# A change to a kernel

A Trainium2 kernel in Tile. Each change is traced through the code before it is run; then its result is given, and at the end why.

## The inputs

From the reference program:

~~~python
D_MODEL = 1024
BATCH = 1
SEQ = 256
DEPTH = 2
HEAD_DIM = 64
NSA_HEADS = 8
NSA_KV_GROUPS = 2
NSA_CMP_BLOCK = 32
NSA_CMP_STRIDE = 16
NSA_CMP_HIDDEN = 128
NSA_SEL_BLOCK = 64
NSA_TOP_N = 16
NSA_WINDOW = 512
MOBA_HEADS = 8
MOBA_BLOCK = 256
MOBA_TOP_K = 3
GLA_HEADS = 4
GLA_DK = D_MODEL // (2 * GLA_HEADS)
GLA_DV = D_MODEL // GLA_HEADS
GLA_GATE_RANK = 16
GLA_TAU = 16.0
GLA_CHUNK = 64
Q_BLOCK = 32
LN_EPS = 1e-5
DEEPNORM_ALPHA = (2.0 * DEPTH) ** 0.25
DEEPNORM_BETA = (8.0 * DEPTH) ** -0.25
NEG = -1e30
FORCE_BONUS = 1e4
NSA_W = NSA_HEADS * HEAD_DIM
NSA_KV_W = NSA_KV_GROUPS * HEAD_DIM
MOBA_W = MOBA_HEADS * HEAD_DIM
MIX_W = NSA_W + MOBA_W
EVEN_SPLITS = (NSA_W, 6 * NSA_KV_W, 3 * NSA_HEADS, NSA_W, MOBA_W, MOBA_W, MOBA_W, MOBA_W)
EVEN_IN = sum(EVEN_SPLITS)
ODD_SPLITS = (GLA_HEADS * GLA_DK, GLA_HEADS * GLA_DK, GLA_HEADS * GLA_DV, GLA_GATE_RANK, GLA_HEADS * GLA_DV)
ODD_IN = sum(ODD_SPLITS)
kernel_name = "nsa_moba_gla_deepnorm_hybrid"
def setup_inputs(seed: int = 0) -> dict:
    key = jax.random.key(seed)
    ks = jax.random.split(key, 16)
    NE = (DEPTH + 1) // 2
    NO = DEPTH // 2
    f32 = jnp.float32
    def nrm(k, shape, scale):
        return jax.random.normal(k, shape, f32) * scale
    L, hd, HID = NSA_CMP_BLOCK, HEAD_DIM, NSA_CMP_HIDDEN
    return {
        "x": jax.random.normal(ks[0], (BATCH, SEQ, D_MODEL), f32),
        "ev_w_in": nrm(ks[1], (NE, D_MODEL, EVEN_IN), D_MODEL ** -0.5),
        "ev_cmp_pos": nrm(ks[2], (NE, 2, L, hd), 0.02),
        "ev_cmp_w1": nrm(ks[3], (NE, 2, L * hd, HID), (L * hd) ** -0.5),
        "ev_cmp_b1": nrm(ks[4], (NE, 2, HID), 0.01),
        "ev_cmp_w2": nrm(ks[5], (NE, 2, HID, hd), HID ** -0.5),
        "ev_w_out": nrm(ks[6], (NE, MIX_W, D_MODEL), DEEPNORM_BETA * MIX_W ** -0.5),
        "ev_ln_g": 1.0 + nrm(ks[7], (NE, D_MODEL), 0.01),
        "ev_ln_b": nrm(ks[8], (NE, D_MODEL), 0.01),
        "od_w_in": nrm(ks[9], (NO, D_MODEL, ODD_IN), D_MODEL ** -0.5),
        "od_gate_w2": nrm(ks[10], (NO, GLA_GATE_RANK, GLA_HEADS * GLA_DK), GLA_GATE_RANK ** -0.5),
        "od_gate_b": nrm(ks[11], (NO, GLA_HEADS * GLA_DK), 0.1),
        "od_gn_g": 1.0 + nrm(ks[12], (NO, GLA_HEADS * GLA_DV), 0.01),
        "od_w_out": nrm(ks[13], (NO, GLA_HEADS * GLA_DV, D_MODEL), DEEPNORM_BETA * (GLA_HEADS * GLA_DV) ** -0.5),
        "od_ln_g": 1.0 + nrm(ks[14], (NO, D_MODEL), 0.01),
        "od_ln_b": nrm(ks[15], (NO, D_MODEL), 0.01),
    }
def setup_inputs(seed=0):
    import zlib
    import numpy as np
    out = dict(_drawn_inputs(seed))
    spreads = {}
    factors = {'ev_cmp_pos': 31.076,
     'ev_cmp_b1': 60.023,
     'ev_ln_g': 15.048,
     'ev_ln_b': 33.942,
     'od_gate_w2': 2.695,
     'od_gate_b': 6.244,
     'od_gn_g': 200.0,
     'od_ln_g': 189.898,
     'od_ln_b': 189.284}
    for name, (base, spread) in spreads.items():
        noise = np.random.default_rng([zlib.crc32(name.encode()), seed]).standard_normal(out[name].shape)
        drawn = base * np.exp(spread * noise) if base else spread * noise
        out[name] = __import__('jax').numpy.asarray(drawn.astype(out[name].dtype))
    for name, factor in factors.items():
        out[name] = (out[name] * factor).astype(out[name].dtype)
    return out
~~~

## The kernel

This version passes the check below. Parts that the changes do not touch are left out, as marked.

~~~python
from contextlib import ExitStack
import concourse.bass as bass
import concourse.tile as tile
from concourse import mybir
from concourse.masks import make_identity
F32 = mybir.dt.float32
F32R = mybir.dt.float32r
BF16 = mybir.dt.bfloat16
I8 = mybir.dt.int8
AF = mybir.ActivationFunctionType
ALU = mybir.AluOpType
AX = mybir.AxisListType
P = 128
D = 1024
S = 256
KC = D // P
NC = S // P
HD = 64
NH = 8
# ... lines 20 to 29 stand in the diff
BANKS = {'d': 3, 's': 2, 't': 2, 'o': 1}
ALPHA = 4.0 ** 0.25
EPS = 1e-5
TAU = 16.0
GH = 4
DV = 256
BIG = 1e30
def build(tc, I, out):
    nc = tc.nc
    V = nc.vector
    A = nc.scalar
    G = nc.gpsimd
    T = nc.tensor
    ENG = {"V": V, "G": G}
    uid = [0]
    def nm(s):
        uid[0] += 1
        return f"{s}_{uid[0]}"
    with ExitStack() as ctx:
        def pool(name, bufs=1, stack=ctx, **kw):
            return stack.enter_context(tc.tile_pool(name=name, bufs=bufs, **kw))
        cp = pool("cp")
# ... lines 52 to 55 left out
        def bank(tag):
            return ps.tile([P, 512], F32, tag=tag, bufs=BANKS[tag], name=nm(tag))
        def split_psum(hi, lo, src):
            A.copy(hi, src)
            V.tensor_sub(lo, src, hi.bitcast(F32))
        def cols(w, *parts):
            def pieces(half):
                out = []
                off = 0
                for c0, n in parts:
                    out.append((lambda r, o=off, n=n: r[:, :, o:o + n], w[:, 4 * half:4 * half + 4, c0:c0 + n]))
                    off += n
                return out
            return pieces
# ... lines 70 to 73 left out
        def add_w(pieces, n, paired=False, fine=False):
            plan.append((pieces, n, paired, fine))
            return len(plan) - 1
# ... lines 77 to 110 left out
        def weights(i, ahead=2):
            top = min(2 * len(plan), 2 * i + 2 + ahead)
            while len(loaded) < top:
                while len(raws) < min(2 * len(plan), len(loaded) + 5):
                    raws.append(load_w(*divmod(len(raws), 2)))
                loaded.append(split_w(*divmod(len(loaded), 2), raws[len(loaded)]))
            return loaded[2 * i:2 * i + 2]
# ... lines 118 to 120 left out
        def denseB(o, w, i, xt):
            xh, xl = xt
            s = slice(i * P, (i + 1) * P)
            terms = []
            for k in range(KC):
                wh, wl = (t[:, k % KH_, s] for t in w[k // KH_])
                terms += [(wh, xh[:, k]), (wh, xl[:, k]), (wl, xh[:, k])]
            products(o, terms)
        def denseA(o, w, c, xt):
            s = slice(c * P, (c + 1) * P)
            terms = []
            for k in range(KC):
                wh, wl = (t[:, k % KH_] for t in w[k // KH_])
                xh, xl = (t[:, k, s] for t in xt)
                terms += [(xh, wh), (xh, wl), (xl, wh)]
            products(o, terms)
# ... lines 137 to 139 left out
        def transpose_rows(src, c, xt, hs_=(0, 1), tag="t"):
            for h in hs_:
                pt = bank(tag)
# ... lines 143 to 149 left out
        def load_x(q, t, h, n):
            xd = I["x"][0].rearrange("(c p) d -> p c d", p=P)
            for c in range(NC):
                q.dma_start(t[c][:, h * n:(h + 1) * n], xd[:, c, h * n:(h + 1) * n])
        idle = cp.tile([P, 512], BF16, tag="lng", name="idle")
# ... lines 155 to 162 left out
        def new_x():
            return [cp.tile([P, D], F32, tag=f"x{c}", name=nm("x")) for c in range(NC)]
        x = new_x()
        load_x(nc.sync, x, 0, D // 2)
        ident = cp.tile([P, P], F32, name="ident")
# ... lines 168 to 171 left out
        lnb = {}
        def load_ln(which):
            for n in ("g", "b"):
                t = cp.tile([P, D], F32, tag="ln" + n, name=nm("ln" + n))
                nc.sync.dma_start(t, I[f"{which}_ln_{n}"].broadcast_to([P, D]))
                lnb[which, n] = t
        class LayerNorm:
            def __init__(self, xv, c, which):
                self.x, self.c, self.w = xv[c], c, which
                self.st = cp.tile([P, 4, 6], F32, tag="lnst", bufs=2, name=nm("lnst"))
# ... lines 182 to 186 left out
            def finish(self, dst):
# ... lines 188 to 193 left out
                if dst is None:
# ... lines 195 to 198 left out
                    G.tensor_tensor(x[:, sl], x[:, sl], b[:, sl], ALU.add)
                    for sl in qs[:3]:
                        V.scalar_tensor_tensor(x[:, sl], x[:, sl], mv[:, 0:1], g[:, sl], ALU.subtract, ALU.mult)
                        V.scalar_tensor_tensor(x[:, sl], x[:, sl], rs[:, 0:1], b[:, sl], ALU.mult, ALU.add)
                    return
                V.tensor_scalar(rs[:, 1:2], mv[:, 0:1], -1.0, None, ALU.mult)
                for sl in qs[:2]:
                    A.activation(x[:, sl], x[:, sl], AF.Identity, bias=rs[:, 1:2])
                    G.tensor_tensor(x[:, sl], x[:, sl], g[:, sl], ALU.mult)
                for sl in qs[2:]:
                    V.scalar_tensor_tensor(x[:, sl], x[:, sl], mv[:, 0:1], g[:, sl], ALU.subtract, ALU.mult)
                for sl in qs[2:] + qs[:2]:
                    V.scalar_tensor_tensor(x[:, sl], x[:, sl], rs[:, 0:1], b[:, sl], ALU.mult, ALU.add)
                    nc.sync.dma_start(dst[:, self.c, sl], x[:, sl])
        We = I["ev_w_in"][0].rearrange("(k p) n -> p k n", p=P)
        Wo = I["ev_w_out"][0]
        WoN = Wo[0:512].rearrange("(g t d) n -> g d t n", g=2, t=4)
        WoM = Wo[512:1024].rearrange("(k p) n -> p k n", p=P)
# ... lines 217 to 229 stand in the diff
            elif kind == "z":
                i_mix[step] = add_w(cols(We, (3352 + 256 * (j - 2), 256)), 256)
        i_eo = []
        for j in range(4):
            cs = slice(256 * j, 256 * j + 256)
            i_eo.append(add_w(lambda half, cs=cs: [(lambda r: r, WoM[:, :, cs])] if half else
                              [(lambda r, g=g: r[g * HD:(g + 1) * HD], WoN[g][:, :, cs]) for g in range(2)], 256))
        vt = lambda j: add_w(cols(Wd, (1024 + 260 * j, 260)), 260)
        i_gv = {j: vt(j) for j in (3, 0, 1)}
        i_gq, i_gk = [], []
        for j in range(2):
            i_gq.append(add_w(cols(Wd, (256 * j, 256)), 256))
            i_gk.append(add_w(cols(Wd, (512 + 256 * j, 256)), 256))
        i_gv[2] = vt(2)
        i_gz = [add_w(cols(Wd, (2064 + 256 * j, 256)), 256) for j in range(4)]
        i_oo = [add_w(cols(WoO, (256 * j, 256)), 256) for j in range(4)]
        raws.append(load_w(0, 0))
        load_x(nc.sync, x, 1, D // 2)
# ... lines 248 to 255 stand in the diff
        G.iota(distc, pattern=[[P, NC], [-16, 16]], base=-31, channel_multiplier=1,
               allow_small_or_imprecise_dtypes=True)
        ahead = cm.tile([P, S], F32, tag="kT2_1", name="ahead")
        b8 = ep.tile([P, NH, S], BF16, name="b8")
        V.tensor_scalar(ahead, dist, 0.0, 8.0 * BIG, ALU.min, ALU.mult)
        V.scalar_tensor_tensor(dist, dist, -4.0, ahead, ALU.mult, ALU.add)
        for h in range(NH):
            V.tensor_scalar(b8[:, h], dist, 2.0 ** -h, None, ALU.mult)
        aheadc = cm.tile([P, NC, 16], F32, name="aheadc")
        bc8 = ep.tile([P, NC, 4, 2, 16], F32, name="bc8")
        seen = ep.tile([P, NC], F32, name="seen")
        V.tensor_scalar(seen, distc[:, :, 0], 0.0, None, ALU.is_ge)
        V.tensor_scalar(aheadc, distc, 0.0, 8.0 * BIG, ALU.min, ALU.mult)
        V.scalar_tensor_tensor(distc, distc, -4.0, aheadc, ALU.mult, ALU.add)
        for t in range(4):
            for g in range(2):
                G.tensor_scalar(bc8[:, :, t, g, :], distc, 2.0 ** -(4 * g + t), None, ALU.mult)
        xt = new_xt()
        with tc.manual_schedule(engines={nc.tensor.engine, nc.scalar.engine, nc.vector.engine}):
# ... lines 275 to 285 left out
            loaded.append(split_w(0, 0, raws[0]))
            warm(1)
            for c in range(NC):
                if c == 1:
                    first((0, 1), False)
                transpose_rows(x[c], c, xt, (1,), "s")
            loaded.append(split_w(0, 1, raws[1]))
            first((0, 1), True)
            for k in range(2, KC, 2):
                first((k, k + 1), False)
                first((k, k + 1), True)
        halves = (slice(0, HD), slice(HD, P))
        def products2(outs, terms):
            for n, (a, b) in enumerate(terms):
                for g, o in enumerate(outs):
                    T.matmul(o, a[halves[g]], b[halves[g]], start=(n == 0), stop=(n == len(terms) - 1))
        KH = ep.tile([P, 2, S], F32R, name="KH")
        KL = ep.tile([P, 2, S], F32R, name="KL")
# ... lines 304 to 318 stand in the diff
        nc.sync.dma_start(rows[32:34, :], I["ev_cmp_b1"][0])
        nc.sync.dma_start(rows[34:42, :], I["od_gn_g"][0].rearrange("(a p) -> a p", p=P))
# ... lines 321 to 341 stand in the diff
                for r in range(2):
                    A.copy(kT2[r * HD:(r + 1) * HD, g, :], pv[g * HD:(g + 1) * HD, r, :])
            s = cm.tile([P, 16, 2, 16], F32, name=f"st{k}")
            G.memset(s[:, :, :, NCMP:], 0.0)
            pos = cst[:, 16 * k:16 * k + 16]
            for g in range(2):
                for u in range(2):
                    src = kT2[:, g, 8 * u:8 * u + 120].rearrange("p (n m) -> p m n", m=8)
# ... lines 350 to 470 stand in the diff
                    vs = slice(b * P + g * HD, b * P + (g + 1) * HD)
                    T.matmul(po[g * HD:(g + 1) * HD, P:S], Vn[:, 1, vs], pts[g][:, 2, b, :], start=False, stop=False,
                             tile_position=(0, g * HD), skip_group_check=True)
            for b in range(2):
                for g in range(2):
                    vs = slice(b * P + g * HD, b * P + (g + 1) * HD)
# ... lines 477 to 510 stand in the diff
        osb = {}
        def keep_o(k, po):
# ... lines 513 to 549 stand in the diff
        def level_mask(li):
            m = cp.tile([P, P], F32, tag="mask", name=nm("mask"))
            mc = cp.tile([P, 32], F32, tag="maskc", name=nm("maskc"))
            if li == 6:
                V.tensor_reduce(diag, ident.rearrange("p (a n) -> p n a", n=32), AX.X, ALU.add)
                return
            tc.keep_in_program_order(G.memset(m, 1.0))
            if li == 5:
                v = m.rearrange("p (n s) -> p n s", s=32)
                G.affine_select(v, v, [[-32, 4], [0, 32]], ALU.is_ge, 0.0, base=0, channel_multiplier=1)
                G.affine_select(m, m, [[1, P]], ALU.is_gt, 0.0, base=0, channel_multiplier=-1)
                G.affine_select(v, v, [[32, 4], [0, 32]], ALU.is_ge, 0.0, base=31, channel_multiplier=-1)
                V.tensor_reduce(mc, m.rearrange("p (a n) -> p n a", n=32), AX.X, ALU.add)
                V.tensor_copy(upper, mc)
                return
            s = 1 << li
            n = P // (2 * s)
            for q in range(2):
                v = m.rearrange("p (n two s) -> p n two s", two=2, s=s)[:, :, 1 - q, :]
                G.affine_select(v, v, [[-2 * s, n], [0, s]], ALU.is_ge, 0.0, base=-s * q, channel_multiplier=1)
# ... lines 570 to 591 stand in the diff
            pd = bank("d")
            denseA(pd[:, :256], w, c, mt)
            ln.piece(pd[:, :256], slice(256 * j, 256 * j + 256))
        def out_proj(i_w, mt, which, dst, after):
            lns = [LayerNorm(x, c, which) for c in range(NC)]
            ws = []
            for j in range(4):
                ws.append(weights(i_w[j], AHEAD_O[j]))
                out_piece(lns[0], ws[j], j, 0, mt)
                if j == 0:
                    out_piece(lns[1], ws[j], j, 1, mt)
            lns[0].finish(dst)
# ... lines 604 to 606 left out
            lns[1].finish(dst)
            after(1)
        out_proj(i_eo, mx, "ev", None, lambda c: transpose_rows(x[c], c, x1t))
        op = pool("op", reuse_waits="tile")
        ob = pool("ob", 2, reuse_waits="tile")
# ... lines 612 to 619 left out
        gwh = ob.tile([P, 512], F32R, tag="mb", name="gwh")
        gwl = ob.tile([P, 512], F32R, tag="mb", name="gwl")
# ... lines 622 to 626 left out
        def v_tile(j, c, ahead):
            pd = bank("d")
# ... lines 629 to 633 left out
        with tc.high_priority():
            pt = bank("t")
# ... lines 636 to 664 left out
                t = cp.tile([P, D], F32, tag="lng" if i == 1 else "lnb", name=nm("dd"))
# ... lines 666 to 694 left out
        def level(s, dd):
# ... lines 696 to 698 left out
            mb_ = ob.tile([P, GH, P], F32, tag="mb", name=nm("mb"))
# ... lines 700 to 714 left out
            if s <= 16:
                for h in range(GH):
                    for j in range(4):
                        js = slice(32 * j, 32 * j + 32)
                        T.matmul(pa[js, 32 * h:32 * h + 32], ma[:, h, js], mb_[:, h, js], start=True, stop=True,
                                 tile_position=(0, 32 * j))
                li = s.bit_length() - 1
# ... lines 722 to 725 left out
            for h in range(GH):
# ... lines 727 to 729 left out
                for a in (0, 64):
                    rows, other = slice(a, a + 64), (64 - a if s == 64 else a)
                    cols_ = slice(other, other + 64)
                    T.matmul(pv[rows, h, cols_], ma[:, h, rows], mb_[:, h, cols_], start=True, stop=True,
                             tile_position=(0, a))
# ... lines 735 to 745 left out
        for j in range(2):
            for i in range(2):
                pd = bank("d")
                denseB(pd[:, :S], weights(i_gq[j]), i, x1t)
                A.activation(gq[:, 2 * j + i], pd[:, :S], AF.Copy, scale=float(P) ** -0.5)
            for i in range(2):
                pd = bank("d")
# ... lines 753 to 755 left out
        for c in range(NC):
            for h in range(GH):
                for j in range(4):
                    js = slice(32 * j, 32 * j + 32)
                    cs = slice(c * P + 32 * j, c * P + 32 * j + 32)
                    o = (c * GH + h) * 32
                    T.matmul(pa[js, o:o + 32], gk[:, h, cs], gq[:, h, cs], start=True, stop=True,
                             tile_position=(0, 32 * j))
# ... lines 764 to 768 left out
        for i, s in enumerate(steps):
# ... lines 770 to 772 left out
            if s == 32:
                pt = bank("t")
# ... lines 775 to 791 left out
        for c in range(NC):
            po = [bank("o"), bank("s")] if c == 0 else [bank("s"), bank("o")]
            outs = [po[h // 2][:, (h % 2) * DV:(h % 2 + 1) * DV] for h in range(GH)]
            for h, o in enumerate(outs):
                vs = slice(h * DV, (h + 1) * DV)
# ... lines 797 to 808 left out
        for j in range(4):
            js = slice(256 * j, 256 * j + 256)
            for c in range(NC):
                pd = bank("d")
                denseA(pd[:, :256], weights(i_gz[j]), c, x1t)
                th = ob.tile([P, 256], F32, tag="tho", bufs=4, name=nm("tho"))
                A.activation(th, pd[:, :256], AF.Tanh, scale=0.5)
                V.scalar_tensor_tensor(th, th, 1.0, pd[:, :256], ALU.add, ALU.mult)
                V.tensor_tensor(gon[:, c, js], gon[:, c, js], th, ALU.mult)
                pt = bank("t")
                ts_ = slice(c * P, (c + 1) * P)
                ks = (2 * j, 2 * j + 1)
                for i, k in enumerate(ks):
                    T.transpose(pt[:, i * P:(i + 1) * P], gon[:, c, k * P:(k + 1) * P], ident)
                for i, k in enumerate(ks):
                    A.activation(m2t[0][:, k, ts_], pt[:, i * P:(i + 1) * P], AF.Copy, scale=gnh[:, k:k + 1])
                for i, k in enumerate(ks):
                    V.scalar_tensor_tensor(m2t[1][:, k, ts_], pt[:, i * P:(i + 1) * P], gnh[:, k:k + 1],
                                           m2t[0][:, k, ts_].bitcast(F32), ALU.mult, ALU.subtract)
        load_ln("od")
        outd = out[0].rearrange("(c p) d -> p c d", p=P)
        out_proj(i_oo, m2t, "od", outd, lambda c: None)
_INS = ["x", "ev_w_in", "ev_cmp_pos", "ev_cmp_w1", "ev_cmp_b1", "ev_cmp_w2", "ev_w_out", "ev_ln_g", "ev_ln_b",
        "od_w_in", "od_gate_w2", "od_gate_b", "od_gn_g", "od_w_out", "od_ln_g", "od_ln_b"]
def kernel(**inputs):
# ... lines 834 to 840 stand in the diff
        arrays[name] = a
        I[name] = nc.dram_tensor(name, a.shape, mybir.dt.from_np(a.dtype), kind="ExternalInput").ap()
    out = nc.dram_tensor("out", (1, S, D), F32, kind="ExternalOutput").ap()
    with tile.TileContext(nc, schedule_with_timeline_sim=True) as tc:
        build(tc, I, out)
    r = run_bass_kernel_spmd(nc, [arrays], core_ids=[0])
    return r.results[0]["out"]
~~~

## The check

Each version is built for the chip and then run in the instruction-level simulator with its race detector on. The run must end, and the outputs must be finite and agree with the reference within bounds. A version can fail by a data race, a semaphore race, a deadlock, NaN or inf, wrong values, a read of memory that it has not written, or a refusal by the build. The simulator fills memory that was never written with NaN and refuses most reads of bytes that still belong to an earlier tile. Tile gives a tile its slot at its first write; tiles of one tag take their slots in the order in which the code first writes them, while other ready work may be reordered; a deadlock over slots is found when the kernel is built.

## Change 1, to the kernel above

~~~diff
--- before.py
+++ after.py
@@ -20,10 +20,13 @@
 NCMP = 15
 WMAX = 280
 AHEAD_O = (2, 2, 1, 5)
-SEQ = 'n0 v0 k0 n1 q0 v1 p1 p0 n2 k1 q1 z0 n3 p2 p3 z1 z2 z3'
-X_AT = 16
+SEQ = """Q0.0 Q0.1 C0.0 N0a C0.1 N0b V0.0 w V0.1 h N0c Q1.0 N0d g Q1.1 N1a v0.0 s N1b v0.1 t k0.0 N1c k0.1 N1d u N2a
+q0.0 N0e N2b q0.1 N1e M0a v1.0 N2c M1a v1.1 N2d k1.0 M0c N3a k1.1 M1c N2e N3b q1.0 M0e q1.1 M1e M2a z0.0 N3c M3a
+z0.1 N3d z1.0 M2c N3e z1.1 M3c z2.0 M2e z2.1 M3e z3.0 z3.1"""
+W1_AT = "Q0.0"
+LN_AT = "v0.0"
+X_AT = "z3.1"
 MK_BUFS = 2
-TH_OWN = 1
 LO_ON = ("VVVV VVVG VVVG VGGG VGGG VGVV VVVG VVVG VVGG VVVV VVVG VGVG VVVG VVGG VVGG VVVV VVVG VVVG "
          "VGVG VGGG VVVG VVVG VGGG VVGG VGGG VGVV VGVG VVVV VVVG VVVG VVVV VVVG VVVV VVVG VGGG").split()
 LEVEL_ON = "G--G VVVG GVVV GVVG GVGG VVVG GVGG VVVV".split()
@@ -217,13 +220,18 @@
         Wd = I["od_w_in"][0].rearrange("(k p) n -> p k n", p=P)
         WoO = I["od_w_out"][0].rearrange("(k p) n -> p k n", p=P)
         i_k = add_w(cols(We, (768, 128), (1024, 128)), 256, fine=True)
-        i_q = [add_w(cols(We, (128 * j, 128), (256 + 128 * j, 128)), 256, True) for j in range(2)]
-        i_cmp = add_w(cols(We, (512, 256)), 256)
-        i_v = add_w(cols(We, (896, 128), (1152, 152)), 280)
         i_mix = {}
         for step in SEQ.split():
-            kind, j = step[0], int(step[1])
-            if kind in "qkv":
+            if step[-2:] != ".0":
+                continue
+            kind, j, step = step[0], int(step[1]), step[:2]
+            if kind == "Q":
+                i_mix[step] = add_w(cols(We, (128 * j, 128), (256 + 128 * j, 128)), 256, True)
+            elif kind == "C":
+                i_mix[step] = add_w(cols(We, (512, 256)), 256)
+            elif kind == "V":
+                i_mix[step] = add_w(cols(We, (896, 128), (1152, 152)), 280)
+            elif kind in "qkv":
                 i_mix[step] = add_w(cols(We, ({"q": 1816, "k": 2328, "v": 2840}[kind] + 256 * j, 256)), 256)
             elif kind == "z" and j < 2:
                 i_mix[step] = add_w(cols(We, (1304 + 128 * j, 128), (1560 + 128 * j, 128)), 256, True)
@@ -248,8 +256,8 @@
         raws.append(load_w(0, 1))
         ev = ExitStack()
         ep = pool("ep", stack=ev, reuse_waits="tile")
-        cm_stack = ExitStack()
-        cm = pool("cm", stack=cm_stack)
+        cm = pool("cm", stack=ev)
+        eb = pool("eb", 2, stack=ev, reuse_waits="tile")
         dist = cm.tile([P, S], F32, tag="kT2_0", name="dist")
         G.iota(dist, pattern=[[-1, S]], base=P, channel_multiplier=1, allow_small_or_imprecise_dtypes=True)
         distc = cm.tile([P, NC, 16], F32, name="distc")
@@ -304,15 +312,6 @@
         weights(i_k)
         for i, pd in enumerate(pks):
             split_psum(KH[:, i], KL[:, i], pd[:, :S])
-        Q = []
-        for j in range(2):
-            for i in range(2):
-                pd = bank("d")
-                denseB(pd[:, :S], weights(i_q[j]), i, xt)
-                q = [ep.tile([P, S], F32R, name=f"Q{n}{2 * j + i}") for n in "hl"]
-                split_psum(*q, pd[:, :S])
-                Q.append(q)
-        weights(i_cmp)
         rows = cp.tile([42, P], F32, name="rows")
         for k in range(2):
             nc.sync.dma_start(rows[16 * k:16 * k + 16, :], I["ev_cmp_pos"][0, k].rearrange("(m r) d -> m (r d)", r=2))
@@ -321,21 +320,32 @@
         w2 = cm.tile([P, 2, 2, HD], F32, name="w2")
         for k in range(2):
             nc.sync.dma_start(w2[:, :, k, :], I["ev_cmp_w2"][0].rearrange("k h d -> h k d"))
-        w1 = []
+        w1 = {}
         for k in range(2):
-            t = cm.tile([P, 16, P], F32, name=f"w1_{k}")
-            nc.sync.dma_start(t, I["ev_cmp_w1"][0, k].rearrange("(m p) h -> p m h", p=P))
-            w1.append(t)
+            for u in range(2):
+                t = cp.tile([P, 8, P], F32, tag=("x0", "x1", "lng", "lnb")[2 * k + u], name=f"w1_{k}{u}")
+                w1[k, u] = t
+        def load_w1():
+            for (k, u), t in w1.items():
+                nc.sync.dma_start(t, I["ev_cmp_w1"][0, k].rearrange("(m p) h -> p m h", p=P)[:, 8 * u:8 * u + 8])
         cst = cp.tile([P, 42], F32, name="cst")
-        pt = bank("t")
-        T.transpose(pt[:, :42], rows, ident[:42, :42])
-        V.tensor_copy(cst, pt[:, :42])
         b1h = cm.tile([P, 2], F32, name="b1h")
-        V.tensor_scalar(b1h, cst[:, 32:34], 0.5, None, ALU.mult)
+        Q = []
+        def queries(j, i):
+            pd = bank("d")
+            denseB(pd[:, :S], weights(i_mix[f"Q{j}"]), i, xt)
+            q = [ep.tile([P, S], F32R, name=f"Q{n}{2 * j + i}") for n in "hl"]
+            split_psum(*q, pd[:, :S])
+            Q.append(q)
         st = []
-        for k in range(2):
+        def cmp_rows(j, k):
             pd = bank("d")
-            denseB(pd[:, :S], weights(i_cmp), k, xt)
+            denseB(pd[:, :S], weights(i_mix["C0"]), k, xt)
+            if k == 0:
+                pt = bank("t")
+                T.transpose(pt[:, :42], rows, ident[:42, :42])
+                V.tensor_copy(cst, pt[:, :42])
+                V.tensor_scalar(b1h, cst[:, 32:34], 0.5, None, ALU.mult)
             kT2 = cm.tile([P, 2, P], F32, tag=f"kT2_{k}", name=f"kT2_{k}")
             pv = pd[:, :S].rearrange("p (u r) -> p r u", r=2)
             for g in range(2):
@@ -350,121 +360,138 @@
                     V.tensor_tensor(s[:, 8 * u:8 * u + 8, g, :NCMP], src,
                                     pos[:, 8 * u:8 * u + 8, None].to_broadcast([P, 8, NCMP]), ALU.add)
             st.append(s)
-        pc = bank("t")
-        for m in range(16):
+        cmp = {}
+        def cmp_w():
+            pc = bank("t")
+            for m in range(16):
+                for k in range(2):
+                    j = 2 * k + m % 2
+                    T.matmul(pc[32 * j:32 * j + 32, :P], st[k][:, m].rearrange("p g n -> p (g n)"),
+                             w1[k, m // 8][:, m % 8], start=(m < 2), stop=(m >= 14), tile_position=(0, 32 * j))
+            cmp["part"] = part = cm.tile([P, P], F32, name="part")
+            V.tensor_copy(part, pc[:, :P])
+            cmp["fold"] = fold = cm.tile([P, 2, 32], F32, name="fold")
+            iv = ident.rearrange("p (k r n) -> p k r n", k=2, r=2)
+            G.tensor_tensor(fold, iv[:, :, 0, :], iv[:, :, 1, :], ALU.add)
+        def cmp_h():
+            ph = bank("t")
+            T.matmul(ph[:, :64], cmp["part"], cmp["fold"].rearrange("p k n -> p (k n)"), start=True, stop=True)
+            cmp["hid"] = hid = cm.tile([P, 2, 32], F32, name="hid")
+            hth = cm.tile([P, 2, 32], F32, tag="kT2_0", name="hth")
+            hu = cm.tile([P, 2, 32], F32, name="hu")
             for k in range(2):
-                j = 2 * k + m % 2
-                T.matmul(pc[32 * j:32 * j + 32, :P], st[k][:, m].rearrange("p g n -> p (g n)"), w1[k][:, m],
-                         start=(m < 2), stop=(m >= 14), tile_position=(0, 32 * j))
-        part = cm.tile([P, P], F32, name="part")
-        V.tensor_copy(part, pc[:, :P])
-        fold = cm.tile([P, 2, 32], F32, name="fold")
-        iv = ident.rearrange("p (k r n) -> p k r n", k=2, r=2)
-        G.tensor_tensor(fold, iv[:, :, 0, :], iv[:, :, 1, :], ALU.add)
-        ph = bank("t")
-        T.matmul(ph[:, :64], part, fold.rearrange("p k n -> p (k n)"), start=True, stop=True)
-        hid = cm.tile([P, 2, 32], F32, name="hid")
-        hth = cm.tile([P, 2, 32], F32, tag="kT2_0", name="hth")
-        hu = cm.tile([P, 2, 32], F32, name="hu")
-        for k in range(2):
-            A.activation(hth[:, k], ph[:, 32 * k:32 * k + 32], AF.Tanh, bias=b1h[:, k:k + 1], scale=0.5)
-            V.tensor_scalar(hu[:, k], ph[:, 32 * k:32 * k + 32], cst[:, 32 + k:33 + k], None, ALU.add)
-        V.scalar_tensor_tensor(hid, hth, 1.0, hu, ALU.add, ALU.mult)
-        pk = bank("t")
-        T.matmul(pk[:, :32], w2[:, 0].rearrange("p a d -> p (a d)"), hid[:, 0], start=True, stop=True)
-        kcf = ep.tile([P, 2, 16], F32, name="kcf")
-        G.memset(kcf, 0.0)
-        for g in range(2):
-            V.tensor_scalar(kcf[halves[g], g], pk[halves[g], 16 * g:16 * g + 16], 0.5, None, ALU.mult)
-        mb = cm.tile([P, NH], F32, name="mb")
-        V.tensor_reduce(mb, ident.rearrange("p (a n) -> p a n", n=16), AX.X, ALU.add)
-        V.tensor_scalar(mb, mb, 0.5, None, ALU.mult)
-        hrep = cm.tile([P, 4, 32], F32, name="hrep")
-        V.tensor_copy(hrep, hid[:, 1:2, :].to_broadcast([P, 4, 32]))
-        pvv = bank("t")
-        T.matmul(pvv[:, :HD], hrep.rearrange("p a n -> p (a n)"), w2[:, 1, 0], start=True, stop=True)
-        vblk = ep.tile([P, NH, HD], F32, name="vblk")
-        V.tensor_tensor(vblk, pvv[:, None, :HD].to_broadcast([P, NH, HD]), mb[:, :, None].to_broadcast([P, NH, HD]),
-                        ALU.mult)
-        cm_stack.close()
-        eb = pool("eb", 2, stack=ev, reuse_waits="tile")
+                A.activation(hth[:, k], ph[:, 32 * k:32 * k + 32], AF.Tanh, bias=b1h[:, k:k + 1], scale=0.5)
+                V.tensor_scalar(hu[:, k], ph[:, 32 * k:32 * k + 32], cst[:, 32 + k:33 + k], None, ALU.add)
+            V.scalar_tensor_tensor(hid, hth, 1.0, hu, ALU.add, ALU.mult)
+            cmp["hrep"] = hrep = cm.tile([P, 4, 32], F32, name="hrep")
+            V.tensor_copy(hrep, hid[:, 1:2, :].to_broadcast([P, 4, 32]))
+        def cmp_g():
+            pk = bank("t")
+            T.matmul(pk[:, :32], w2[:, 0].rearrange("p a d -> p (a d)"), cmp["hid"][:, 0], start=True, stop=True)
+            kcf = cmp["kcf"] = ep.tile([P, 2, 16], F32, name="kcf")
+            G.memset(kcf, 0.0)
+            for g in range(2):
+                V.tensor_scalar(kcf[halves[g], g], pk[halves[g], 16 * g:16 * g + 16], 0.5, None, ALU.mult)
+            mb = cm.tile([P, NH], F32, name="mb")
+            V.tensor_reduce(mb, ident.rearrange("p (a n) -> p a n", n=16), AX.X, ALU.add)
+            V.tensor_scalar(mb, mb, 0.5, None, ALU.mult)
+            pvv = bank("t")
+            T.matmul(pvv[:, :HD], cmp["hrep"].rearrange("p a n -> p (a n)"), w2[:, 1, 0], start=True, stop=True)
+            vblk = cmp["vblk"] = ep.tile([P, NH, HD], F32, name="vblk")
+            V.tensor_tensor(vblk, pvv[:, None, :HD].to_broadcast([P, NH, HD]),
+                            mb[:, :, None].to_broadcast([P, NH, HD]), ALU.mult)
         Vn = ep.tile([P, NC, 256], F32, name="Vn")
         sig = ep.tile([P, NC, NH, 3], F32, name="sig")
-        for c in range(NC):
+        def values(j, c):
             pd = bank("d")
-            denseA(pd[:, :280], weights(i_v), c, xt)
+            denseA(pd[:, :280], weights(i_mix["V0"]), c, xt)
             V.tensor_copy(Vn[:, c], pd[:, :256])
             A.activation(sig[:, c], pd[:, 256:280].rearrange("p (h b) -> p h b", b=3), AF.Exp, scale=-1.0)
-        V.tensor_scalar(sig, sig, 1.0, None, ALU.add)
-        V.reciprocal(sig, sig)
-        psT = bank("t")
-        for n in range(2):
-            for t in range(4):
-                T.matmul(psT[32 * t:32 * t + 32, :S], kcf.rearrange("p g n -> p (g n)"),
-                         Q[t][n].bitcast(F32), start=(n == 0), stop=(n == 1), tile_position=(0, 32 * t))
-        scT = eb.tile([P, S], F32, tag="ng", name="scT")
-        A.copy(scT, psT[:, :S])
-        pss = bank("s")
-        for c in range(NC):
-            T.transpose(pss[:, c * P:(c + 1) * P], scT[:, c * P:(c + 1) * P], ident)
-        pcT = ep.tile([P, NC, P], F32, name="pcT")
-        sc = ep.tile([P, 16, 16], F32, name="sc")
-        V.tensor_tensor(sc, pss[:, :256].rearrange("p (a n) -> p a n", n=16),
-                        bc8.rearrange("p c t g n -> p (c t g) n"), ALU.add)
-        scm = ep.tile([P, 16], F32, name="scm")
-        V.tensor_reduce(scm, sc, AX.X, ALU.max)
-        V.tensor_tensor(sc, sc, scm[:, :, None].to_broadcast([P, 16, 16]), ALU.subtract)
-        A.activation(sc, sc, AF.Exp, scale=0.125)
-        scl = ep.tile([P, 16], F32, name="scl")
-        V.tensor_reduce(scl, sc, AX.X, ALU.add)
-        V.reciprocal(scl, scl)
-        for c in range(NC):
-            V.scalar_tensor_tensor(scl[:, 8 * c:8 * c + 8].rearrange("p (t g) -> p t g", g=2),
-                                   scl[:, 8 * c:8 * c + 8].rearrange("p (t g) -> p t g", g=2), seen[:, c:c + 1],
-                                   sig[:, c].rearrange("p (g t) b -> p t g b", g=2)[:, :, :, 0], ALU.mult, ALU.mult)
-        V.tensor_tensor(sc, sc, scl[:, :, None].to_broadcast([P, 16, 16]), ALU.mult)
-        pt = bank("t")
-        for c in range(NC):
-            T.transpose(pt[:, c * P:(c + 1) * P], sc[:, 8 * c:8 * c + 8, :].rearrange("p a n -> p (a n)"), ident)
-        V.tensor_copy(pcT, pt[:, :256].rearrange("p (c q) -> p c q", c=2))
-        def exps(pS, c, h, sm):
-            nb, w = pS.shape[1], P * (c + 1)
-            ng = eb.tile([P, 2, S], F32, tag="ng", name=nm("ng"))
-            pr = eb.tile([P, 2, S], F32, tag="pr", bufs=3, name=nm("pr"))
-            for b in range(nb):
-                V.tensor_tensor_reduce(ng[:, b, :w], pS[:, b], b8[:, h, S - w:], -0.125, 3e38, ALU.add, ALU.min,
-                                       sm[:, 0, b:b + 1])
-                A.activation(pr[:, b, :w], ng[:, b, :w], AF.Exp, bias=sm[:, 0, b:b + 1], scale=-1.0,
-                             accum_out=sm[:, 1, b:b + 1])
-            return pr
-        def sums():
-            return eb.tile([P, 2, 3, 2], F32, tag="sm", bufs=4, name=nm("sm"))
-        def nsa_pair(t):
-            pts = [eb.tile([P, 3, 2, P], F32, tag="PT", bufs=3, name=nm("PT")) for g in range(2)]
+            if c == 1:
+                V.tensor_scalar(sig, sig, 1.0, None, ALU.add)
+                V.reciprocal(sig, sig)
+        def cmp_s():
+            psT = bank("t")
+            for n in range(2):
+                for t in range(4):
+                    T.matmul(psT[32 * t:32 * t + 32, :S], cmp["kcf"].rearrange("p g n -> p (g n)"),
+                             Q[t][n].bitcast(F32), start=(n == 0), stop=(n == 1), tile_position=(0, 32 * t))
+            cmp["scT"] = scT = eb.tile([P, S], F32, tag="ng", name="scT")
+            A.copy(scT, psT[:, :S])
+        def cmp_t():
+            pss = bank("t")
             for c in range(NC):
-                w = P * (c + 1)
-                pS = [bank("s")[:, :2 * w].rearrange("p (b k) -> p b k", b=2) for g in range(2)]
-                qh, ql = (q[:, c * P:(c + 1) * P] for q in Q[t])
-                kh, kl = (k[:, :, :w] for k in (KH, KL))
-                products2(pS, [(qh, kh), (ql, kh), (qh, kl)])
-                sm = sums()
-                prs = [exps(pS[g], c, 4 * g + t, sm[:, g]) for g in range(2)]
-                V.reciprocal(sm[:, :, 2], sm[:, :, 1])
-                V.tensor_tensor(sm[:, :, 2], sm[:, :, 2], sig[:, c].rearrange("p (g t) b -> p t g b", g=2)[:, t, :, 1:3],
-                                ALU.mult)
-                for g, pr in enumerate(prs):
+                T.transpose(pss[:, c * P:(c + 1) * P], cmp["scT"][:, c * P:(c + 1) * P], ident)
+            sc = cmp["sc"] = ep.tile([P, 16, 16], F32, name="sc")
+            V.tensor_tensor(sc, pss[:, :256].rearrange("p (a n) -> p a n", n=16),
+                            bc8.rearrange("p c t g n -> p (c t g) n"), ALU.add)
+            scm = ep.tile([P, 16], F32, name="scm")
+            V.tensor_reduce(scm, sc, AX.X, ALU.max)
+            V.tensor_tensor(sc, sc, scm[:, :, None].to_broadcast([P, 16, 16]), ALU.subtract)
+            A.activation(sc, sc, AF.Exp, scale=0.125)
+            scl = ep.tile([P, 16], F32, name="scl")
+            V.tensor_reduce(scl, sc, AX.X, ALU.add)
+            V.reciprocal(scl, scl)
+            for c in range(NC):
+                cs = scl[:, 8 * c:8 * c + 8].rearrange("p (t g) -> p t g", g=2)
+                V.scalar_tensor_tensor(cs, cs, seen[:, c:c + 1],
+                                       sig[:, c].rearrange("p (g t) b -> p t g b", g=2)[:, :, :, 0], ALU.mult, ALU.mult)
+            V.tensor_tensor(sc, sc, scl[:, :, None].to_broadcast([P, 16, 16]), ALU.mult)
+        def cmp_u():
+            pt = bank("t")
+            for c in range(NC):
+                T.transpose(pt[:, c * P:(c + 1) * P], cmp["sc"][:, 8 * c:8 * c + 8, :].rearrange("p a n -> p (a n)"),
+                            ident)
+            pcT = cmp["pcT"] = ep.tile([P, NC, P], F32, name="pcT")
+            V.tensor_copy(pcT, pt[:, :256].rearrange("p (c q) -> p c q", c=2))
+        def exps(pS, pr, h, sm):
+            w = pS.shape[1]
+            ng = eb.tile([P, S], F32, tag="ng", bufs=4, name=nm("ng"))
+            V.tensor_tensor_reduce(ng[:, :w], pS, b8[:, h, S - w:], -0.125, 3e38, ALU.add, ALU.min, sm[:, 0:1])
+            A.activation(pr, ng[:, :w], AF.Exp, bias=sm[:, 0:1], scale=-1.0, accum_out=sm[:, 1:2])
+        def new_pr():
+            return eb.tile([P, 2, S], F32, tag="pr", bufs=6, name=nm("pr"))
+        def new_sm():
+            return eb.tile([P, 2, 2, 3], F32, tag="sm", bufs=8, name=nm("sm"))
+        pairs = {}
+        def nsa_scores(t, c):
+            w = P * (c + 1)
+            pS = [bank("s")[:, :2 * w].rearrange("p (b k) -> p b k", b=2) for g in range(2)]
+            qh, ql = (q[:, c * P:(c + 1) * P] for q in Q[t])
+            kh, kl = (k[:, :, :w] for k in (KH, KL))
+            products2(pS, [(qh, kh), (ql, kh), (qh, kl)])
+            sm = new_sm()
+            prs = [new_pr() for g in range(2)]
+            for g in range(2):
+                for b in range(2):
+                    exps(pS[g][:, b], prs[g][:, b, :w], 4 * g + t, sm[:, g, b])
+            V.reciprocal(sm[:, :, :, 2], sm[:, :, :, 1])
+            V.tensor_tensor(sm[:, :, :, 2], sm[:, :, :, 2],
+                            sig[:, c].rearrange("p (g t) b -> p t g b", g=2)[:, t, :, 1:3], ALU.mult)
+            for g in range(2):
+                for b in range(2):
+                    V.tensor_scalar(prs[g][:, b, :w], prs[g][:, b, :w], sm[:, g, b, 2:3], None, ALU.mult)
+            pairs["n", t, c] = prs
+        def new_pt():
+            return [eb.tile([P, 3, 2, P], F32, tag="PT", bufs=4, name=nm("PT")) for g in range(2)]
+        def nsa_transposes(t, c):
+            if ("N", t) not in pairs:
+                pairs["N", t] = new_pt()
+            for g, pr in enumerate(pairs["n", t, c]):
+                pt = bank("t")
+                for kc in range(c + 1):
                     for b in range(2):
-                        V.tensor_scalar(pr[:, b, :w], pr[:, b, :w], sm[:, g, 2, b:b + 1], None, ALU.mult)
-                    pt = bank("t")
-                    for kc in range(c + 1):
-                        for b in range(2):
-                            o = (2 * kc + b) * P
-                            T.transpose(pt[:, o:o + P], pr[:, b, kc * P:(kc + 1) * P], ident)
-                    dst = pts[g][:, 0] if c == 0 else pts[g][:, 1:3].rearrange("p a b q -> p (a b) q")
-                    A.copy(dst, pt[:, :2 * w].rearrange("p (a q) -> p a q", q=P))
+                        o = (2 * kc + b) * P
+                        T.transpose(pt[:, o:o + P], pr[:, b, kc * P:(kc + 1) * P], ident)
+                PT = pairs["N", t][g]
+                dst = PT[:, 0] if c == 0 else PT[:, 1:3].rearrange("p a b q -> p (a b) q")
+                A.copy(dst, pt[:, :2 * P * (c + 1)].rearrange("p (a q) -> p a q", q=P))
+        def nsa_outputs(t):
+            pts = pairs["N", t]
             po = bank("o")
             for g in range(2):
-                T.matmul(po[g * HD:(g + 1) * HD, :S], vblk[:, 2 * t + g, :], pcT.rearrange("p c q -> p (c q)"),
+                T.matmul(po[g * HD:(g + 1) * HD, :S], cmp["vblk"][:, 2 * t + g, :],
+                         cmp["pcT"].rearrange("p c q -> p (c q)"),
                          start=True, stop=False, tile_position=(0, g * HD), skip_group_check=True)
             for b in range(2):
                 for g in range(2):
@@ -477,34 +504,42 @@
                     T.matmul(po[g * HD:(g + 1) * HD, :S], Vn[:, 0, vs], pts[g][:, 0:2, b, :], start=False,
                              stop=(b == 1), tile_position=(0, g * HD), skip_group_check=True)
             keep_o(t, po)
-        def moba_pair(t):
-            pts = []
+        def moba_scores(t):
             pS = [bank("s") for g in range(2)]
-            for c in range(NC):
+            for c in reversed(range(NC)):
                 o, w = P * c, P * (c + 1)
                 qh, ql = (q[:, c * P:(c + 1) * P] for q in mQ[t])
                 kh, kl = (k[:, :w] for k in mK[t])
                 products2([p[:, o:o + w] for p in pS], [(qh, kh), (ql, kh), (qh, kl)])
-            sm = [sums() for c in range(NC)]
+            sm = new_sm()
+            prs = [new_pr() for g in range(2)]
             for g in range(2):
-                PT = eb.tile([P, 3, 2, P], F32, tag="PT", bufs=3, name=nm("PTm"))[:, :, 0, :]
+                for c in range(NC):
+                    o, w = P * c, P * (c + 1)
+                    exps(pS[g][:, o:o + w], prs[g][:, c, :w], 2 * t + g, sm[:, g, c])
+            V.reciprocal(sm[:, :, :, 2], sm[:, :, :, 1])
+            for g in range(2):
+                for c in range(NC):
+                    w = P * (c + 1)
+                    V.tensor_scalar(prs[g][:, c, :w], prs[g][:, c, :w], sm[:, g, c, 2:3], None, ALU.mult)
+            pairs["m", t] = prs
+        def moba_transposes(t):
+            pairs["M", t] = new_pt()
+            for g, pr in enumerate(pairs["m", t]):
                 pt = bank("t")
                 for c in range(NC):
-                    w = P * (c + 1)
-                    pr = exps(pS[g][:, P * c:P * c + w].rearrange("p (b k) -> p b k", b=1), c, 2 * t + g, sm[c][:, g])
-                    V.reciprocal(sm[c][:, g, 2, :1], sm[c][:, g, 1, :1])
-                    V.tensor_scalar(pr[:, 0, :w], pr[:, 0, :w], sm[c][:, g, 2, :1], None, ALU.mult)
                     for kc in range(c + 1):
                         o = (c + kc) * P
-                        T.transpose(pt[:, o:o + P], pr[:, 0, kc * P:(kc + 1) * P], ident)
-                A.copy(PT, pt[:, :3 * P].rearrange("p (a q) -> p a q", q=P))
-                pts.append(PT)
+                        T.transpose(pt[:, o:o + P], pr[:, c, kc * P:(kc + 1) * P], ident)
+                A.copy(pairs["M", t][g][:, :, 0, :], pt[:, :3 * P].rearrange("p (a q) -> p a q", q=P))
+        def moba_outputs(t):
             po = bank("o")
             for c in range(NC):
                 for kc in range(c + 1):
                     for g in range(2):
                         vs = slice((2 * t + g) * HD, (2 * t + g + 1) * HD)
-                        T.matmul(po[g * HD:(g + 1) * HD, c * P:(c + 1) * P], Vm[:, kc, vs], pts[g][:, c + kc, :],
+                        T.matmul(po[g * HD:(g + 1) * HD, c * P:(c + 1) * P], Vm[0][:, kc, vs],
+                                 pairs["M", t][g][:, c + kc, 0, :],
                                  start=(kc == 0), stop=(kc == c), tile_position=(0, g * HD), skip_group_check=True)
             keep_o(4 + t, po)
         mx = new_xt()
@@ -513,37 +548,38 @@
             t = ep.tile([P, S], F32, tag="osb", bufs=8, name=nm("osb"))
             A.activation(t, po[:, :S], AF.Copy, scale=0.5)
             osb[k] = t
-        def gate(k, w, i):
+        def gate(j, i):
+            k = 2 * j + i
             pd = bank("d")
-            denseB(pd[:, :S], w, i, xt)
+            denseB(pd[:, :S], weights(i_mix[f"z{j}"]), i, xt)
             pz = pd[:, :S]
-            th = eb.tile([P, S], F32, tag="th" if TH_OWN else "mk0", bufs=TH_OWN or MK_BUFS, name=nm("th"))
-            g2 = eb.tile([P, S], F32, tag="g2" if TH_OWN else "mk1", bufs=TH_OWN or MK_BUFS, name=nm("g2"))
+            th = eb.tile([P, S], F32, tag="th", bufs=1, name=nm("th"))
+            g2 = eb.tile([P, S], F32, tag="g2", bufs=1, name=nm("g2"))
             A.activation(th, pz, AF.Tanh, scale=0.5)
             V.scalar_tensor_tensor(g2, th, 1.0, pz, ALU.add, ALU.mult)
             V.tensor_tensor(g2, g2, osb[k], ALU.mult)
             A.copy(mx[0][:, k, :], g2)
             V.tensor_sub(mx[1][:, k, :], g2, mx[0][:, k, :].bitcast(F32))
-        Vm = cp.tile([P, NC, D // 2], F32, tag="x0", name="Vm")
         mQ, mK = {}, {}
-        def moba_q(j):
-            q = cp.tile([P, 2, 2, S], F32R, tag="x1", name=nm("mq"))
-            for i in range(2):
-                pd = bank("d")
-                denseB(pd[:, :S], weights(i_mix[f"q{j}"]), i, xt)
-                mQ[2 * j + i] = [q[:, i, n] for n in range(2)]
-                split_psum(*mQ[2 * j + i], pd[:, :S])
-        def moba_k(j):
-            for i in range(2):
-                pd = bank("d")
-                denseB(pd[:, :S], weights(i_mix[f"k{j}"]), i, xt)
-                mK[2 * j + i] = [eb.tile([P, S], F32R, tag=f"mk{n}", bufs=MK_BUFS, name=nm("mk")) for n in range(2)]
-                split_psum(*mK[2 * j + i], pd[:, :S])
-        def moba_v(j):
-            for c in range(NC):
-                pd = bank("d")
-                denseA(pd[:, :256], weights(i_mix[f"v{j}"]), c, xt)
-                V.tensor_copy(Vm[:, c, 256 * j:256 * j + 256], pd[:, :256])
+        def moba_q(j, i):
+            if i == 0:
+                mQ["tile"] = cp.tile([P, 2, 2, S], F32R, tag="x1", name=nm("mq"))
+            pd = bank("d")
+            denseB(pd[:, :S], weights(i_mix[f"q{j}"]), i, xt)
+            mQ[2 * j + i] = [mQ["tile"][:, i, n] for n in range(2)]
+            split_psum(*mQ[2 * j + i], pd[:, :S])
+        def moba_k(j, i):
+            pd = bank("d")
+            denseB(pd[:, :S], weights(i_mix[f"k{j}"]), i, xt)
+            mK[2 * j + i] = [eb.tile([P, S], F32R, tag=f"mk{n}", bufs=MK_BUFS, name=nm("mk")) for n in range(2)]
+            split_psum(*mK[2 * j + i], pd[:, :S])
+        Vm = []
+        def moba_v(j, c):
+            if not Vm:
+                Vm.append(cp.tile([P, NC, D // 2], F32, tag="x0", name="Vm"))
+            pd = bank("d")
+            denseA(pd[:, :256], weights(i_mix[f"v{j}"]), c, xt)
+            V.tensor_copy(Vm[0][:, c, 256 * j:256 * j + 256], pd[:, :256])
         lvm = cp.tile([P, 5, 32], I8, name="lvm")
         upper = cp.tile([P, 32], I8, name="upper")
         diag = cp.tile([P, 32], F32, name="diag")
@@ -570,22 +606,31 @@
                 G.affine_select(v, v, [[2 * s, n], [0, s]], ALU.is_ge, 0.0, base=s - 1 + s * q, channel_multiplier=-1)
             V.tensor_reduce(mc, m.rearrange("p (a n) -> p n a", n=32), AX.X, ALU.add)
             V.tensor_copy(lvm[:, li], mc)
-        def gates(j):
-            for i in range(2):
-                gate(2 * j + i, weights(i_mix[f"z{j}"]), i)
-        does = {"n": nsa_pair, "p": moba_pair, "q": moba_q, "k": moba_k, "v": moba_v, "z": gates}
+        dense = {"Q": queries, "C": cmp_rows, "V": values, "q": moba_q, "k": moba_k, "v": moba_v, "z": gate}
+        stages = {"Na": lambda t: nsa_scores(t, 1), "Nb": lambda t: nsa_scores(t, 0),
+                  "Nc": lambda t: nsa_transposes(t, 1), "Nd": lambda t: nsa_transposes(t, 0), "Ne": nsa_outputs,
+                  "Ma": moba_scores, "Mc": moba_transposes, "Me": moba_outputs}
+        alone = {"w": cmp_w, "h": cmp_h, "g": cmp_g, "s": cmp_s, "t": cmp_t, "u": cmp_u}
         masks = iter(range(7))
-        for n, step in enumerate(SEQ.split()):
-            does[step[0]](int(step[1]))
-            if step[0] in "qkvz":
-                for li in masks:
-                    level_mask(li)
-                    break
-            if n == 1:
-                load_ln("ev")
-            if n == X_AT:
-                x = new_x()
-                load_x(A, x, 0, D)
+        with tc.manual_schedule(engines={nc.tensor.engine}):
+            for step in SEQ.split():
+                if "." in step:
+                    dense[step[0]](int(step[1]), int(step[3]))
+                    if step[0] in "qkz" and step[3] == "1":
+                        for li in masks:
+                            level_mask(li)
+                            break
+                elif len(step) == 3:
+                    stages[step[0] + step[2]](int(step[1]))
+                else:
+                    alone[step]()
+                if step == W1_AT:
+                    load_w1()
+                if step == LN_AT:
+                    load_ln("ev")
+                if step == X_AT:
+                    x = new_x()
+                    load_x(A, x, 0, D)
         ev.close()
         x1t = new_xt()
         def out_piece(ln, w, j, c, mt):
@@ -834,7 +879,7 @@
     import numpy as np
     import concourse.bacc as bacc
     from concourse.bass_utils import run_bass_kernel_spmd
-    nc = bacc.Bacc("TRN2", target_bir_lowering=False, num_devices=1)
+    nc = bacc.Bacc("TRN2", target_bir_lowering=False, num_devices=1, dynamic_dma_scratch_size=1024)
     arrays, I = {}, {}
     for name in _INS:
         a = np.ascontiguousarray(inputs[name])
~~~

### Trace

1. Hunks in order.
   - Constants: a new `SEQ` of fine steps, `W1_AT`, `LN_AT`, `X_AT="z3.1"`; `TH_OWN` goes.
   - Weight plan: `i_q`, `i_cmp`, `i_v` now come from the `SEQ` loop.
   - Pools: `cm` moves onto `ev`, and `eb` opens right after it.
   - The `Q` block becomes `queries`.
   - `w1` becomes four `cp` tiles on tags x0, x1, lng, lnb, loaded by `load_w1`.
   - The compression code is split into `cmp_rows`, `cmp_w/h/g/s/t/u`.
   - `exps`, `pr` (6 buffers), `sm` (8), `PT` (4) and `ng` (4) are reshaped.
   - `nsa_*` and `moba_*` stages are split, `gate` takes (j, i), and `Vm` becomes lazy.
   - The driver loop runs under a manual schedule of TensorE.
   - DMA scratch becomes 1024.

2. Plan order against use. Entries are added at each ".0" step: Q0, C0, V0, Q1, v0, k0, q0, v1, k1, q1, z0, z1, z2, z3. `step[-2:] != ".0"` skips stage names, and `step[:2]` gives "Q0". `weights(i)` returns `loaded[2*i:2*i+2]`, and first calls in `SEQ` follow the same order. Late second calls are Q0.1, C0.1 (after N0a), V0.1 and Q1.1, with z2.1 before z3.0. Does any reach back past a newer weight? C0.1 runs before V0.0, V0.1 before Q1.0, v0.1 before k0.0, q0.1 before v1.0. Each pair closes before the next entry is used; the ordering matches.

3. x tags. `x` occupies x0 and x1, each P by 1024 F32. `w1[0,0]` on x0 is P by 8 by 128 F32, 4096 bytes, so the size matches. Its first write is in `load_w1`, after Q0.0. The `x` rows were last read by transposes inside the manual block, which precedes it. `w1` is last read in `cmp_w` (step w). `Vm` takes x0 at v0.0 and `mq` takes x1 at q0.0, both after w. lng and lnb hold `w1[1,0]` and `w1[1,1]`; `load_ln("ev")` runs after v0.0, also after w. `idle` used lng earlier, from `warm`. First-write orders by tag are x0: x, w1, Vm, x; x1: x, w1, mq0, mq1, x; lng, up to `load_ln("ev")`: idle, w1, ln. The code writes them in that order, although `cp.tile` is called earlier.

4. mq lifetime on x1, one slot. mQ from q0 serves t=0,1; q1 writes mQ 2,3. The readers of q0 are M0a and M1a, both after q0.1 and before q1.0. The readers of q1 are M2a (after q1.1) and M3a. M3a stands in `SEQ` as "M1c N2e N3b q1.0" preceded by "M0c N3a k1.1", which are N steps, and after z0.0 "N3c M3a". It comes after q1.1. The last `new_x` is at z3.1, after M3a. The tag works.

5. mk slots: `mk0`, `mk1`, `MK_BUFS`=2. k0 writes t=0 and t=1. k1.0 writes t=2 and needs the slot of t=0, read by M0a; M0a precedes k1.0. k1.1 needs t=1, read by M1a, which precedes it as "v1.0 N2c M1a v1.1 N2d k1.0". The TensorE order of the manual schedule is satisfied.

6. Stage readiness. N0a needs Q[0] (Q0.0 done) and sig[:,1].
   - `nsa_scores(0,1)` at N0a does `V.tensor_tensor(sm..., sig[:, c]...)`, with c=1.
   - `sig` is written in `values`, which runs at V0.0 and V0.1.
   - In `SEQ`: "Q0.0 Q0.1 C0.0 N0a C0.1 N0b V0.0 w V0.1".
   - So N0a and N0b read `sig` in program order before any write of it.

   Does another line write `sig` earlier? The allocation is `sig = ep.tile([P, NC, NH, 3], F32, name="sig")`, and its only writers in the diff are `A.activation(sig[:, c], ...)` and the add and reciprocal, all in `values`. The manual schedule names only `nc.tensor.engine`, so Vector work may be reordered, but dependencies are traced in the order the code emits: the read at N0a is recorded before the write at V0.1, so no RAW edge exists and the write becomes a WAR successor.

7. Is the text order really as read? The first `SEQ` line is `"""Q0.0 Q0.1 C0.0 N0a C0.1 N0b V0.0 w V0.1 h ...`. N0a has length 3, so it calls `stages["Na"](0)`, which is `nsa_scores(0, 1)`, immediately. Nothing in `nsa_scores` is deferred: the `tensor_tensor` on `sm[:, :, :, 2]` is emitted there with `[:, t, :, 1:3]` of `sig[:, 1]`. The read is a tile region with no earlier writer. Tile gives a slot at the first write, so here the tile has no slot at the read. The outcome is a read of unwritten memory.

8. Remaining places, briefly.
   - PT: four buffers, taken two per pair. N0 takes two at N0c, N1 at N1c, N2 at N2c; N0e precedes N2c, so two are free. M0c follows N1e; M1c follows M0c while N2 and M0 hold four, and N2e comes after M1c in "k1.1 M1c N2e". M1c requires two more buffers when N2 (N2c) and M0 (M0c) are live with M0e still to come.
   - That PT count is 6 live against 4 if `new_pt` counts two per call. `N2c` takes buffers 5,6 (N0's slots); M0c takes 7,8 (N1's slots, freed at N1e); M1c takes 9,10, N2's slots, freed at N2e.
   - A TensorE order M1c, then N2e: the transposes of M1c write PSUM, and only the `A.copy` into PT waits. M1c needs two `bank("t")` slots, of which there are two, so its transposes issue; the copies wait for N2e on PE, which follows. N2e needs `bank("o")` and N2's own PT, all written by then: N2d precedes. N2e's matmuls do not need "t", so the chain resolves.

9. pr: six buffers, two per score stage. N0a, N0b and N1a hold six; N0c (after h) frees two before N1a. N1b takes N0b's, freed at N0d. N2a takes N1a's, freed at N1c; N2b takes N1b's, freed at N1d. M0a takes N2a's, freed at N2c, which follows M0a; M0a's PE work is only scores into "s" banks, and its evacuation through `ng` does not need PE, though `exps` writes `pr` and so waits for N2c's transposes. N2c comes soon after with no "s" demand. This resolves.

10. b1h and cst. `b1h` is written in `cmp_rows(k=0)` and read in `cmp_h`, later. `kcf` (g) precedes s, and Q[2], Q[3] come at Q1.0 and Q1.1 before s. `pcT` at u precedes N0e. `part` at w precedes h. These orders hold, unlike `sig`.

11. Operand legality. `tensor_scalar` and transposes use F32 in SBUF. GpSimd touches only SBUF (`fold`, `kcf` memset, `st`). The DMA scratch cut to 1024 concerns GpSimd descriptor rings; the printed DMAs use `nc.sync` and `A`, which the Trainium skill gives as hardware-generated, with no SBUF ring.

12. Weighing. The `sig` read at N0a and again at N0b comes ahead of its only writers at V0.0 and V0.1, on every schedule, because dependencies follow code order. The PT and pr pressure closes on order. The forecast is that this version fails first by reading memory never written.

Verdict before the run: it reads memory that it has not written, or goes out of bounds (chance of passing: 4 in 100).

### Result

The version was refused by the build.

~~~text
AssertionError: In a pool, same tags must have the same bufs, align_bytes and offset, but bufs 2 != 4 or align_bytes 32 != 32 or offset None != None for ng
  line 890, in kernel: build(tc, I, out)
  line 626, in build: alone[step]()
  line 419, in cmp_s: cmp["scT"] = scT = eb.tile([P, S], F32, tag="ng", name="scT")
~~~

## Trying a fix

Inside pool `eb` the tag `ng` carries two buffer counts. `N0a` runs `exps` first, whose tile asks for `bufs=4`. Later step `s` calls `cmp_s`, where `scT` names no count and takes the 2 of `pool("eb", 2, ...)`; hence 2 != 4, while alignment and offset agree. The change raised `ng` in `exps` to 4 and left `scT` behind. A repair can state one count; 4 at `scT` keeps the enlarged buffering. The other `eb` tags agree. A second fault stands behind the assertion, as steps 6 and 7 show: `N0a` and `N0b` read `sig` before `V0.0` and `V0.1` write it. Their `sig` reads must follow `V0.1`, which also emits the add and reciprocal. Moving these stages leaves the weight plan Q0, C0, V0, Q1 intact.

~~~diff
--- before.py
+++ after.py
@@ -21,5 +21,5 @@
 WMAX = 280
 AHEAD_O = (2, 2, 1, 5)
-SEQ = """Q0.0 Q0.1 C0.0 N0a C0.1 N0b V0.0 w V0.1 h N0c Q1.0 N0d g Q1.1 N1a v0.0 s N1b v0.1 t k0.0 N1c k0.1 N1d u N2a
+SEQ = """Q0.0 Q0.1 C0.0 C0.1 V0.0 V0.1 N0a w N0b h N0c Q1.0 N0d g Q1.1 N1a v0.0 s N1b v0.1 t k0.0 N1c k0.1 N1d u N2a
 q0.0 N0e N2b q0.1 N1e M0a v1.0 N2c M1a v1.1 N2d k1.0 M0c N3a k1.1 M1c N2e N3b q1.0 M0e q1.1 M1e M2a z0.0 N3c M3a
 z0.1 N3d z1.0 M2c N3e z1.1 M3c z2.0 M2e z2.1 M3e z3.0 z3.1"""
@@ -417,5 +417,5 @@
                     T.matmul(psT[32 * t:32 * t + 32, :S], cmp["kcf"].rearrange("p g n -> p (g n)"),
                              Q[t][n].bitcast(F32), start=(n == 0), stop=(n == 1), tile_position=(0, 32 * t))
-            cmp["scT"] = scT = eb.tile([P, S], F32, tag="ng", name="scT")
+            cmp["scT"] = scT = eb.tile([P, S], F32, tag="ng", bufs=4, name="scT")
             A.copy(scT, psT[:, :S])
         def cmp_t():
~~~

Both users of `ng` now ask for four [P, S] buffers, and every `sig` read is emitted after the reciprocal. Six `pr` buffers still suffice: each score stage follows the transposes of the stage three before it. `M1c` can wait for `PT` until `N2e` without blocking TensorE. The remaining risk is the SBUF total, since `cm` and `eb` now live together, and the left-out weight buffering under the fixed TensorE order. Passing is more likely than not. Chance of passing: 72 in 100.

The patched version passed the check.

The run confirms that one count for `ng` clears the refusal and that the moved stages build and agree with the reference; it was not run on a chip. It cures both faults, though the `sig` move was not tested alone.

## Why change 1 failed

The deciding rule is the one the build states: within a pool, all tiles of one tag declare the same buffer count, and a call without `bufs` takes the pool's default. In the earlier passing kernel both `ng` calls in `eb` left `bufs` out. That shared default protected them, until one call was given its own count.

On a chip. The build refuses this version, so no program exists and nothing reaches a chip.

The trace in hindsight. Step 1 noted "`ng` (4)", yet no step compared the other `ng` call. Steps 3 to 5 followed tags through their lifetimes and step 11 checked operands, but nothing compared the `bufs` that two calls declare under one tag. Printing `scT` beside `eb`'s default of 2 would have shown the refusal.

Steps 6 and 7 named an unwritten `sig` read at N0a. That order is in the code, but its outcome was not run. Building got past N0a and stopped at s, so no refusal came while that call was traced; whether a later stage of the build would refuse the read stays open. Step 12's forecast that the version fails first by that read was wrong, because the refusal over `ng` came first. In the patched version N0a and N0b follow V0.1, so the read comes after the add and the reciprocal.

Step 9 shifted the `pr` slots by one stage. N0a, N0b and N1a fill six; N1b needs N0a's two, freed at N0c. M0a needs N1b's, freed at N1d, so it does not wait for N2c. Step 4's first quotation for M3a does not contain M3a; its later order, "z0.0 N3c M3a", is right. Step 11's claim that `tensor_scalar` and transposes use F32 in SBUF is too broad: `cmp_h` and `cmp_g` run `V.tensor_scalar` on the PSUM tiles `ph` and `pk`, and the transposes write PSUM, all of which is legal.

To carry over. When a change adds or alters `bufs` on a tagged tile, find every other tile call with that tag in the same pool and compare counts, filling in the pool's default where `bufs` is absent. The message asks the same of `align_bytes` and `offset`.
